# A change to a kernel

A Trainium2 kernel in raw Bass. Each change is traced through the code before it is run; then its result is given, and at the end why.

## The inputs

From the reference program:

~~~python
D_MODEL = 2048
BATCH = 1
SEQ = 256
DEPTH = 1
HEAD_DIM = 64
N_Q_HEADS = 16
N_KV_HEADS = 4
Q_PER_KV = N_Q_HEADS // N_KV_HEADS
ATTN_WIDTH = N_Q_HEADS * HEAD_DIM
KV_WIDTH = N_KV_HEADS * HEAD_DIM
WINDOW = 128
BLOCK = 128
NUM_BUCKETS = 32
MAX_EXACT = NUM_BUCKETS // 2
MAX_DISTANCE = 128
CONV_CHANNELS = D_MODEL // 2
CONV_WIDTH = 31
D_FF = ((8 * D_MODEL + 3 * 256 - 1) // (3 * 256)) * 256
EPS = 1e-6
IN_SIZES = [ATTN_WIDTH, KV_WIDTH, KV_WIDTH, CONV_CHANNELS, CONV_CHANNELS, D_MODEL, D_MODEL]
IN_WIDTH = sum(IN_SIZES)
IN_SPLITS = [int(s) for s in np.cumsum(IN_SIZES)[:-1]]
N_MOD = 6
kernel_name = "hybrid_swa_sink_conformer_conv_gated_block"
_drawn_inputs = setup_inputs
def setup_inputs(seed: int = 0) -> dict:
    key = jax.random.key(seed)
    ks = jax.random.split(key, 24)
    nrm = lambda k, shape, s: jax.random.normal(k, shape, jnp.float32) * s
    d = D_MODEL
    return {
        "x": nrm(ks[0], (BATCH, SEQ, d), 1.0),
        "c": nrm(ks[1], (BATCH, d), 1.0),
        "w_ada": nrm(ks[2], (DEPTH, d, N_MOD * d), 0.5 * d ** -0.5),
        "b_ada": nrm(ks[3], (DEPTH, N_MOD * d), 0.02),
        "norm_mix_g": 1.0 + nrm(ks[4], (DEPTH, d), 0.02),
        "w_in": nrm(ks[5], (DEPTH, d, IN_WIDTH), d ** -0.5),
        "q_norm_g": 1.0 + nrm(ks[6], (DEPTH, HEAD_DIM), 0.02),
        "k_norm_g": 1.0 + nrm(ks[7], (DEPTH, HEAD_DIM), 0.02),
        "attn_sinks": nrm(ks[8], (DEPTH, N_Q_HEADS), 0.5),
        "rel_bias": nrm(ks[9], (NUM_BUCKETS, N_Q_HEADS), 0.5),
        "w_attn_out": nrm(ks[10], (DEPTH, ATTN_WIDTH, d), ATTN_WIDTH ** -0.5),
        "conv_w": nrm(ks[11], (DEPTH, CONV_WIDTH, CONV_CHANNELS), CONV_WIDTH ** -0.5),
        "conv_b": nrm(ks[12], (DEPTH, CONV_CHANNELS), 0.02),
        "conv_ln_g": 1.0 + nrm(ks[13], (DEPTH, CONV_CHANNELS), 0.02),
        "conv_ln_b": nrm(ks[14], (DEPTH, CONV_CHANNELS), 0.02),
        "w_conv_out": nrm(ks[15], (DEPTH, CONV_CHANNELS, d), CONV_CHANNELS ** -0.5),
        "w_mix_out": nrm(ks[16], (DEPTH, d, d), d ** -0.5),
        "norm_ffn_g": 1.0 + nrm(ks[17], (DEPTH, d), 0.02),
        "w_ffn_in": nrm(ks[18], (DEPTH, d, 2 * D_FF), d ** -0.5),
        "w_ffn_out": nrm(ks[19], (DEPTH, D_FF, d), D_FF ** -0.5),
    }
def setup_inputs(seed=0):
    import zlib
    import numpy as np
    out = dict(_drawn_inputs(seed))
    spreads = {}
    factors = {'b_ada': 2.994,
     'norm_mix_g': 8.0,
     'q_norm_g': 8.0,
     'k_norm_g': 8.0,
     'attn_sinks': 139.947,
     'rel_bias': 3.959,
     'conv_b': 8.0,
     'conv_ln_g': 29.52,
     'conv_ln_b': 30.882,
     'norm_ffn_g': 8.0}
    for name, (base, spread) in spreads.items():
        noise = np.random.default_rng([zlib.crc32(name.encode()), seed]).standard_normal(out[name].shape)
        drawn = base * np.exp(spread * noise) if base else spread * noise
        out[name] = __import__('jax').numpy.asarray(drawn.astype(out[name].dtype))
    for name, factor in factors.items():
        out[name] = (out[name] * factor).astype(out[name].dtype)
    return out
~~~

## The kernel

This version passes the check below. Parts that the changes do not touch are left out, as marked.

~~~python
from contextlib import ExitStack
import concourse.bass as bass
from concourse import mybir
f32 = mybir.dt.float32
f32r = mybir.dt.float32r
ALU = mybir.AluOpType
ACT = mybir.ActivationFunctionType
P = 128
D = 2048
TOK = 256
HEAD = 64
HEADS = 16
KV = 4
CONV_W = 31
CONV_C = D // 2
DFF = 5632
EPS = 1e-6
MASKED = -1.0e30
COLS = 512
GT = COLS // P
UK = 2
KT = D // P
AT_T = HEADS * HEAD // P
CT_T = CONV_C // P
FT = DFF // P
RING = 4
LEAD = 3
U_D = KT // UK
U_H = AT_T // UK
U_F = FT // UK
Q0, K0, V0, CA0, CB0, GA0, GC0 = 0, 8, 10, 12, 20, 28, 44
Z_T = 60
N_PROJ = 7
N_GATE = 8
LEAD_ADA = 8
WIDE = 2 * COLS
U_PROJ = 0
U_GATE = U_PROJ + N_PROJ * U_D
U_MERGE = U_GATE + N_GATE * U_D
U_CONV = U_MERGE + 4 * U_H
U_MIX = U_CONV + 4 * U_H
U_FIN = U_MIX + 4 * U_D
U_FOUT = U_FIN + 11 * 2 * U_D
U_END = U_FOUT + 4 * U_F
T_PROJ = 0
T_GATE = T_PROJ + N_PROJ * GT
T_MERGE = T_GATE + N_GATE * GT
T_CONV = T_MERGE + 4 * GT
T_MIX = T_CONV + 4 * GT
T_FIN = T_MIX + 4 * GT
T_FOUT = T_FIN + 11 * 2 * GT
LEAD_U = LEAD_ADA // 2 * U_D
A_PROJ = LEAD_U
A_MERGE = A_PROJ + N_PROJ * U_D
A_CONV = A_MERGE + U_D
A_MIX = A_CONV + KT
A_FOUT = A_MIX + 3 * U_D
SMALL = 9
CLEARS = 6
TAPS = [4, 5, 4, 5, 5, 4, 4, 0]
class Steps:
    def __init__(self, eng, sem):
        self.eng, self.sem, self.n, self.round = eng, sem, 0, 0
    def step(self, ins):
        ins.then_inc(self.sem, 1)
        self.n += 1
    def wait(self, upto=None):
        self.eng.wait_ge(self.sem, self.round + (self.n if upto is None else upto))
    def each(self, rounds, per):
        at = self.n
        with self.eng.Fori(0, rounds) as i:
            self.round = i * per
            yield i
            assert self.n - at == per, f"{self.n - at} steps a round, not {per}"
        self.round = 0
        self.n = at + rounds * per
def hold(eng, sem, value, started):
    eng.wait_ge(started, 1)
    eng.wait_ge(sem, value)
def build(nc, x, w_ada, w_in, vectors, taps, q_norm_g, k_norm_g, attn_sinks, rel_bias, w_attn_out,
          w_conv_out, w_mix_out, w_ffn_in, w_ffn_out, squares, onehot, out):
    toeplitz = nc.dram_tensor("toeplitz_rows", (HEADS, 3 * P), f32, kind="Internal")
    with ExitStack() as ctx:
        base = 1152
        at = {"free": base}
        def place(name, shape, dt=f32, offset=None):
            size = 4
            for s in shape[1:]:
                size *= s
            if offset is None:
                offset = at["free"]
                at["free"] += (size + 31) // 32 * 32
            return nc.alloc_sbuf_tensor_at(name, shape, dt, offset=offset)
        def sem(name):
            return ctx.enter_context(nc.semaphore(name))
# ... lines 96 to 99 left out
        ada = [place(f"ada{s}", [P, UK, COLS]) for s in range(RING)]
# ... lines 101 to 105 left out
        ident, flip, swap, head_mean = (sq4[:, n, :] for n in range(4))
# ... lines 107 to 110 left out
        gain = place("gain", [P, KT])
# ... lines 112 to 119 left out
        qk_g = place("qk_gain", [P, 5])
# ... lines 121 to 126 left out
        stats = place("softmax_stats", [P, 5, 4])
        s_max, s_neg, s_den, s_sink, s_rec = (stats[:, n, :] for n in range(5))
# ... lines 129 to 132 left out
        wide_done = place("wide_acc_done", [P, WIDE], offset=uo)
        acc_done = wide_done[:, COLS:]
        eps = place("eps", [P, 1])
        zo = at["free"]
        z = place("z", [P, Z_T, TOK], offset=zo)
        attn = place("attn_split", [P, CB0 + CT_T, TOK], f32r, offset=zo)
        norm_in, norm_to = z[:, GA0:GA0 + 2, :], z[:, GA0 + 2:GA0 + 4, :]
        xn = place("xn", [P, KT, TOK], offset=zo + GA0 * TOK * 4)
        xtok = place("x_rows", [P, 2, D], offset=zo)
        bo = zo + Z_T * TOK * 4
        bias = place("bias", [P, HEADS, 2 * P], offset=bo)
        conv_sq = place("conv_sq", [P, CT_T, TOK], offset=bo)
        conv = place("conv_split", [P, CT_T, 2, TOK], f32r, offset=bo)
# ... lines 146 to 161 left out
        ps = [ctx.enter_context(nc.psum_tensor(f"ps{b}", [P, 512], f32)) for b in range(8)]
# ... lines 163 to 170 left out
        ada_here = [sem(f"ada_here{s}") for s in range(RING)]
        ada_free = sem("ada_free")
# ... lines 173 to 175 left out
        act_self, dve_self, pool_self = sem("act_self"), sem("dve_self"), sem("pool_self")
# ... lines 177 to 182 left out
        cleared = sem("cleared")
# ... lines 184 to 186 left out
        h_val, h_hi, h_ready = sem("h_val"), sem("h_hi"), sem("h_ready")
        z_out = sem("z_out")
        norm_sq, norm_ms, norm_root, k_ready = (
            sem("norm_sq"), sem("norm_ms"), sem("norm_root"), sem("k_ready"))
        swapped, k_padded, v_t, v_out, cb_sig = (
            sem("swapped"), sem("k_padded"), sem("v_t"), sem("v_out"), sem("cb_sig"))
        q_ready = sem("q_ready")
        now_ready, s_done, neg_ready, exp_ready, rec_ready, p_ready = (
            sem("now_ready"), sem("s_done"), sem("neg_ready"), sem("exp_ready"), sem("rec_ready"),
            sem("p_ready"))
        pt_done, pt_out, o_done, o_hi, o_out = (
            sem("pt_done"), sem("pt_out"), sem("o_done"), sem("o_hi"), sem("o_out"))
        conv_out, mean_sum, centered, csq_ready, var_sum, croot, cnorm, silu_ready, chi, conv_ready = (
# ... lines 200 to 208 left out
        def _(sp):
            def weights(u, w, row, col):
                number, slot = u
                sp.wait_ge(w_split, number + 1)
                sp.dma_start(raw[slot][:, :, :],
                             w[row:row + UK * P, bass.ds(col, COLS)].rearrange("(a p) n -> p a n", p=P)
                             ).then_inc(raw_here[slot], 16)
            def ada_unit(number, slot, row, col):
                sp.wait_ge(ada_free, number + 1)
                sp.dma_start(ada[slot][:, :, :],
                             w_ada[bass.ds(row, UK * P), bass.ds(col, COLS)].rearrange("(a p) n -> p a n", p=P)
                             ).then_inc(ada_here[slot], 16)
            sp.dma_start(rowsT[:, :], vectors).then_inc(c_here, 16)
            for half in range(2):
                with sp.Fori(0, 2) as n:
                    for k in range(U_D):
                        sp.wait_ge(ada_free, n * U_D + (half * LEAD_U // 2 + k + 1))
                        sp.dma_start(wide_ada[k % RING][:, :, :],
                                     w_ada[k * UK * P:(k + 1) * UK * P, bass.ds(n * D + half * WIDE, WIDE)]
                                     .rearrange("(a p) n -> p a n", p=P)).then_inc(ada_here[k % RING], 16)
            for k in range(LEAD):
                weights((U_PROJ + k, k), w_in, k * UK * P, 0)
            with sp.Fori(0, N_PROJ) as g:
                for k in range(U_D):
                    n = k + LEAD
                    weights((g * U_D + (U_PROJ + n), n % RING), w_in, n % U_D * UK * P, (g + n // U_D) * COLS)
                    if k == 0:
                        sp.wait_ge(ada_free, LEAD_U + RING)
                    ada_unit(g * U_D + (A_PROJ + k), k % RING, k * UK * P, g * COLS + LEAD_ADA * COLS)
            for k in range(LEAD, U_D):
# ... lines 239 to 241 left out
                    weights((g * U_D + (U_GATE + k), k % RING), w_in, k * UK * P, g * COLS + N_PROJ * COLS)
            for k in range(4 * U_H):
                weights((U_MERGE + k, k % RING), w_attn_out, k % U_H * UK * P, k // U_H * COLS)
                a = k - LEAD - 1
                if 0 <= a < U_D:
                    ada_unit(A_MERGE + a, a % RING, a * UK * P, 15 * COLS)
            with sp.Fori(0, 4) as g:
                for k in range(U_H):
                    weights((g * U_H + (U_CONV + k), k % RING), w_conv_out, k * UK * P, g * COLS)
                    sp.wait_ge(ada_free, g * 4 + (A_CONV + k + 1))
                    sp.dma_start(ada[k][:, 0, :],
                                 w_ada[bass.ds(g * (4 * P) + k * P, P), 16 * COLS:17 * COLS]
                                 ).then_inc(ada_here[k], 16)
            for k in range(LEAD):
                weights((U_MIX + k, k), w_mix_out, k * UK * P, 0)
            with sp.Fori(0, 3) as g:
                for k in range(U_D):
                    n = k + LEAD
                    weights((g * U_D + (U_MIX + n), n % RING), w_mix_out, n % U_D * UK * P, (g + n // U_D) * COLS)
                    ada_unit(g * U_D + (A_MIX + k), k % RING, k * UK * P, (g + 17) * COLS)
            for k in range(LEAD, U_D):
                weights((U_MIX + 3 * U_D + k, k % RING), w_mix_out, k * UK * P, 3 * COLS)
# ... lines 264 to 277 left out
            for g in range(4):
                sp.wait_ge(rows_ready, 2 * (g + 1))
                sp.dma_start(out[:, g * COLS:(g + 1) * COLS].rearrange("(b p) n -> p b n", p=P),
                             out_rows[g][:, :, :]).then_inc(stored, 16)
            sp.wait_ge(stored, 4 * 16)
        @block.gpsimd
        def _(pool):
            pool.memset(ones[:, :], 1.0).then_inc(cleared, 1)
            pool.memset(eps[:, :], EPS).then_inc(cleared, 1)
            pool.memset(table[:, :], MASKED).then_inc(cleared, 1)
            pool.memset(padded[:, :], 0.0).then_inc(cleared, 1)
            pool.memset(v_now[:, :, :], 0.0).then_inc(cleared, 1)
            pool.memset(kz[:, :, :, :], 0.0).then_inc(cleared, 1)
        @block.scalar
        def _(act):
            def split_high(number, slot, turn):
                act.wait_ge(raw_here[slot], turn)
                act.wait_ge(w_used, number + 1)
                act.activation(w_hi[slot][:, :, :], raw[slot][:, :, :], ACT.Copy).then_inc(hi_ready, 1)
            def ahead(first, k, i=0, per=0):
                n = first + k + LEAD
                if n < U_END:
                    split_high(i * per + n, n % RING, i * (per // RING * 16) + (n // RING + 1) * 16)
            def lows(tile, groups3, used):
                for t in range(GT):
                    if t < GT - 1:
                        act.wait_ge(tile_done, groups3 + (t + 1))
                    else:
                        act.wait_ge(w_used, used)
                    act.wait_ge(bank_free, tile + (t + 3))
                    act.activation(low[t % 2][:, :], ps[t][:, TOK:], ACT.Copy).then_inc(low_ready, 1)
# ... lines 309 to 312 left out
            for n, v in ((0, q_norm_g), (4, k_norm_g)):
                for h in range(2):
                    act.dma_start(qk_g[h * HEAD:(h + 1) * HEAD, n:n + 1], v).then_inc(small_here, 16)
            act.dma_start(sinks[:, :], attn_sinks.broadcast_to([P, HEADS])).then_inc(small_here, 16)
            for b in range(2):
                act.dma_start(xtok[:, b, :], x[b * P:(b + 1) * P, :]).then_inc(x_here, 16)
            act.wait_ge(c_here, 16)
            act.activation(c_col, c_col, ACT.Silu).then_inc(c_ready, 1)
            act.wait_ge(rows_t, 1)
            act.wait_ge(cleared, CLEARS)
            act.activation(table[:, P:2 * P], ps[6][0:HEADS, :P], ACT.Copy).then_inc(table_ready, 1)
            act.wait_ge(table_ready, 1)
            act.dma_start(toeplitz.ap(), table[:, :]).then_inc(table_stored, 16)
# ... lines 326 to 332 left out
            act.wait_ge(sum_ready, 1)
            act.wait_ge(cleared, CLEARS)
            act.activation(rstd[:, :], ps[4][:, :TOK], ACT.Sqrt, bias=eps[:, :], scale=1.0 / D
                           ).then_inc(root_ready, 1)
            for b in range(HEADS // 2):
                act.wait_ge(flipped, b + 1)
                act.activation(bias[:, 2 * b:2 * b + 2, :], ps[5 + b % 2][:, :], ACT.Copy).then_inc(bias_out, 1)
            def high_h(first, t, shift):
                act.wait_ge(h_val, first + t + 1)
                act.activation(hs[:, t, 0, :], xn[:, t, :], ACT.Identity, bias=mod[:, shift + t:shift + t + 1]
                               ).then_inc(h_hi, 1)
# ... lines 344 to 354 left out
            with act.Fori(0, N_PROJ - 2) as g:
                for k in range(U_D - 1):
                    ahead(U_PROJ + 2 * U_D, k, g, U_D)
                    if k == 0:
                        act.activation(norm_in, z[:, bass.ds(g * 2, 2), :], ACT.Square).then_inc(norm_sq, 1)
                    if k == 2:
                        hold(act, norm_ms, g + 1, cleared)
                        act.activation(norm_to, ps[4][:, :], ACT.Sqrt, bias=eps[:, :]).then_inc(norm_root, 1)
                lows(g * GT + (T_PROJ + 2 * GT), g * 3 + 6, g * U_D + (U_PROJ + 3 * U_D + RING))
                ahead(U_PROJ + 2 * U_D, U_D - 1, g, U_D)
            act.wait_ge(v_t, 1)
            act.activation(vt[:, :, :], ps[6][:, :], ACT.Copy).then_inc(v_out, 1)
            act.wait_ge(bank_free, T_GATE + GT)
            act.activation(z[:, CB0:CB0 + CT_T, :], z[:, CB0:CB0 + CT_T, :], ACT.Sigmoid).then_inc(cb_sig, 1)
            act.activation(s_rec, sinks[:, 0:4], ACT.Exp, scale=0.0).then_inc(cb_sig, 1)
            act.wait_ge(v_out, 1)
            act.wait_ge(q_ready, 5)
            with act.Fori(0, N_GATE // 2) as m:
                for h in range(2):
                    u = U_GATE + h * U_D
                    for k in range(U_D - 1):
                        ahead(u, k, m, 2 * U_D)
                        if k == 0:
                            act.activation(taps_now[:, :], conv_wT[:, m * 2 + h, :], ACT.Copy).then_inc(now_ready, 1)
                            act.activation(q_now[:, :], z[:, m * 2 + h, :], ACT.Copy).then_inc(now_ready, 1)
                            act.activation(sink_now[:, :], sinks[:, bass.ds(m * 4 + 2 * h, 2)], ACT.Copy
                                           ).then_inc(now_ready, 1)
                            act.activation(bias_now[:, :, :], bias[:, bass.ds(m * 4 + 2 * h, 2), :], ACT.Copy
                                           ).then_inc(now_ready, 1)
                            act.activation(v_now[:, :, HEAD:2 * HEAD], vt[:, :, bass.ds(m * HEAD, HEAD)],
                                           ACT.Copy).then_inc(now_ready, 1)
                        if k == 3:
                            act.wait_ge(neg_ready, m * 2 + (h + 1))
# ... lines 388 to 400 left out
                            ins.then_inc(p_ready, 1)
                        if k == 6:
                            act.wait_ge(pt_done, m * 2 + (h + 1))
                            for hd in range(2):
                                act.activation(probT[:, hd, :], ps[6 + hd][:, :3 * P], ACT.Copy
                                               ).then_inc(pt_out, 1)
                    hold(act, o_done, m * 2 + (h + 1), cleared)
                    act.activation(attn[:, m * 2 + h, :], ps[4][:, :TOK], ACT.Copy).then_inc(o_hi, 1)
                    lows(m * (2 * GT) + (T_GATE + h * GT), m * 6 + (T_GATE // GT + h) * 3,
                         m * (2 * U_D) + (u + U_D + RING))
                    ahead(u, U_D - 1, m, 2 * U_D)
            for k in range(4 * U_H):
                if k % U_H == U_H - 1:
# ... lines 414 to 433 left out
                if k in (10, 11):
                    for t in range((k - 10) * 4, (k - 9) * 4):
                        act.wait_ge(silu_ready, t + 1)
                        act.activation(conv[:, t, 0, :], z[:, CA0 + t, :], ACT.Copy).then_inc(chi, 1)
                if k >= 12:
                    gate = z[:, GC0 + (k - 12) * GT:GC0 + (k - 11) * GT, :]
                    act.activation(gate, gate, ACT.Sigmoid).then_inc(gate_sig, 1)
            def merged_high(i, at):
                for t in range(GT):
                    hold(act, m_val, i * GT + (at * GT + t + 1), cleared)
                    act.activation(hs[:, i * GT + (at * GT + t), 0, :], val[t][:, :], ACT.Copy).then_inc(m_hi, 1)
            def squares_of(i, at):
                for t in range(GT):
                    hold(act, x2_ready, i * GT + (at * GT + t + 1), cleared)
                    act.activation(val[t][:, :], xT[:, i * GT + (at * GT + t), :], ACT.Square).then_inc(x2_sq, 1)
            def group(u, tile, units, i, at, after=None):
                for k in range(units - 1):
                    ahead(u + at * units, k, i, units)
                    if k == 0 and after:
                        after(i, at - 1)
                lows(i * GT + (tile + at * GT), i * 3 + (tile // GT + at) * 3, i * units + (u + (at + 1) * units + RING))
                ahead(u + at * units, units - 1, i, units)
# ... lines 456 to 490 left out
            def rows(g):
                act.wait_ge(o_t, g + 1)
                for b in range(2):
                    act.activation(out_rows[g][:, b, :], ps[4 + b][:, :], ACT.Copy).then_inc(rows_ready, 1)
# ... lines 495 to 502 left out
        def _(dve):
            me = Steps(dve, dve_self)
            def split_low(number, slot):
                dve.wait_ge(hi_ready, number + 1)
                dve.tensor_tensor(w_lo[slot][:, :, :], raw[slot][:, :, :], w_hi[slot][:, :, :].bitcast(f32),
                                  ALU.subtract).then_inc(w_split, 1)
            def ahead(first, k, i=0, per=0):
                n = first + k + LEAD
                if n < U_END:
                    split_low(i * per + n, n % RING)
            def leave(tile, to):
                for t in range(GT):
                    dve.wait_ge(low_ready, tile + (t + 1))
                    dve.tensor_tensor(to(t), ps[t][:, :TOK], low[t % 2][:, :], ALU.add).then_inc(bank_free, 1)
            def ada_unit(first, k, i=0, per=U_D, slots=ada, acc=acc, done=acc_done):
                n = first + k
                dve.wait_ge(ada_here[n % RING], i * (per // RING * 16) + (n // RING + 1) * 16)
                for a in range(UK):
                    kt = UK * k + a
                    rows = slots[n % RING][:, a, :]
                    to = done if kt == KT - 1 else acc
                    if kt == 0:
                        dve.wait_ge(ada_free, i * per + (n + RING))
                        ins = dve.tensor_scalar(acc[:, :], rows, c_col[:, 0:1], None, ALU.mult)
                    else:
                        if a == 0:
                            dve.wait_ge(ada_free, i * per + (n + RING))
                        else:
                            me.wait()
                        ins = dve.scalar_tensor_tensor(out=to[:, :], in0=rows, scalar=c_col[:, kt:kt + 1],
                                                       in1=acc[:, :], op0=ALU.mult, op1=ALU.add)
                    if a == 0:
                        me.step(ins)
                    else:
                        ins.then_inc(ada_free, 1)
            def mod_out(count, col, tiles=GT):
                dve.wait_ge(mod_sum, count)
                me.step(dve.tensor_tensor(mod[:, bass.ds(col, tiles)], ps[7][:, 0:tiles],
                                          rowsT[:, bass.ds(col + 16, tiles)], ALU.add))
# ... lines 542 to 545 left out
            def h_value(first, t):
                dve.scalar_tensor_tensor(out=xn[:, t, :], in0=xT[:, t, :], scalar=gain[:, t:t + 1],
                                         in1=rstd[:, :], op0=ALU.mult, op1=ALU.mult).then_inc(h_val, 1)
            def h_split(first, t, shift):
                dve.wait_ge(h_val, first + t + 1)
                dve.wait_ge(h_hi, first + t + 1)
                dve.scalar_tensor_tensor(out=hs[:, t, 1, :], in0=xn[:, t, :],
                                         scalar=mod[:, shift + t:shift + t + 1],
                                         in1=hs[:, t, 0, :].bitcast(f32), op0=ALU.add, op1=ALU.subtract
                                         ).then_inc(h_ready, 1)
            def gains(half):
                now = slice(half * KT // 2, (half + 1) * KT // 2)
                me.wait()
                me.step(dve.scalar_tensor_tensor(out=gain[:, now], in0=mod[:, KT + now.start:KT + now.stop],
                                                 scalar=1.0, in1=g_mix[:, now], op0=ALU.add, op1=ALU.mult))
                me.wait()
            for g in range(4):
                for k in range(U_D):
# ... lines 564 to 582 left out
            me.step(dve.tensor_scalar(qk_g[:, 0:1], qk_g[:, 0:1], HEAD ** -0.5, None, ALU.mult))
            me.wait()
            me.step(dve.tensor_copy(qk_g[:, 1:4], qk_g[:, 0:1].broadcast_to([P, 3])))
            mod_out(4, KT + KT // 2, 2 * GT)
# ... lines 587 to 595 left out
            def proj(g, first, norms):
                for k in range(U_D):
                    if k == U_D - 1:
                        leave(g * GT + (T_PROJ + first * GT), lambda t: z[:, g * GT + (first * GT + t), :])
                    if k == 6:
                        mod_out(g + (first + LEAD_ADA // 2 + 1), g * GT + (first + LEAD_ADA - 1) * GT)
                    ahead(U_PROJ + first * U_D, k, g, U_D)
                    ada_unit(A_PROJ + first * U_D, k, g)
                    if norms and k == 3:
                        part = z[:, bass.ds(g * 2, 2), :]
                        dve.wait_ge(norm_root, g + 1)
                        me.step(dve.reciprocal(norm_to, norm_to))
                        me.wait()
                        dve.scalar_tensor_tensor(out=part, in0=part, scalar=qk_g[:, bass.ds(g, 1)], in1=norm_to,
                                                 op0=ALU.mult, op1=ALU.mult).then_inc(q_ready, 1)
            for g in me.each(2, U_D + 1):
                proj(g, 0, False)
            for g in me.each(N_PROJ - 2, U_D + 2):
                proj(g, 2, True)
            dve.wait_ge(swapped, 1)
            dve.wait_ge(q_ready, 5)
            sw = ps[5][:, :].rearrange("p (t n) -> p t n", n=TOK)
            dve.tensor_copy(kz[0:HEAD, 0, 0:KV:2, :], z[0:HEAD, K0:V0, :])
            dve.tensor_copy(kz[0:HEAD, 0, 1:KV:2, :], sw[0:HEAD, :, :])
            dve.tensor_copy(kz[HEAD:P, 1, 1:KV:2, :], z[HEAD:P, K0:V0, :])
            dve.tensor_copy(kz[HEAD:P, 1, 0:KV:2, :], sw[HEAD:P, :, :]).then_inc(k_padded, 1)
            mod_out(LEAD_ADA // 2 + N_PROJ + 1, (LEAD_ADA + N_PROJ - 1) * GT)
            dve.wait_ge(cb_sig, 2)
            per = 2 * (1 + CONV_W + 3 + 1)
            for m in me.each(N_GATE // 2, per):
                for h in range(2):
# ... lines 627 to 629 left out
                    for k in range(U_D):
                        if k == U_D - 1:
                            leave(m * (2 * GT) + (T_GATE + h * GT),
                                  lambda t: z[:, m * (2 * GT) + (GA0 + h * GT + t), :])
                            dve.wait_ge(o_hi, m * 2 + (h + 1))
                            dve.tensor_tensor(attn[:, m * 2 + (CB0 + h), :], ps[4][:, :TOK],
                                              attn[:, m * 2 + h, :].bitcast(f32), ALU.subtract).then_inc(o_out, 1)
                        ahead(u, k, m, 2 * U_D)
                        if k == 0:
                            me.step(dve.tensor_tensor(padded[:, CONV_W - 1:], z[:, m * 2 + (CA0 + h), :],
                                                      z[:, m * 2 + (CB0 + h), :], ALU.mult))
                            dve.wait_ge(now_ready, m * 10 + (5 * h + 5))
                        if k == 2:
                            dve.wait_ge(s_done, m * 2 + (h + 1))
# ... lines 644 to 651 left out
                            me.step(ins)
                            me.wait()
                            me.step(dve.tensor_scalar(s_neg, s_max, -1.0, None, ALU.mult))
                            me.wait()
                            dve.tensor_tensor(s_sink.rearrange("p (h b) -> p h b", b=2),
                                              s_neg.rearrange("p (h b) -> p h b", b=2),
                                              sink_now[:, :, None].broadcast_to([P, 2, 2]), ALU.add
                                              ).then_inc(neg_ready, 1)
                        if k == 4:
                            dve.wait_ge(exp_ready, m * 2 + (h + 1))
                            me.step(dve.tensor_tensor(s_den, s_den, s_sink, ALU.add))
                            me.wait()
                            dve.reciprocal(s_rec, s_den).then_inc(rec_ready, 1)
                        if k == 0:
                            glu = me.n
                            last = [glu, glu]
                        for tap in range(sum(TAPS[:k]), sum(TAPS[:k + 1])):
                            odd = tap % 2
                            now, of = padded[:, tap:tap + TOK], conv_acc[:, odd, :]
                            me.wait(last[odd])
                            if tap == 0:
                                ins = dve.tensor_scalar(of, now, taps_now[:, 0:1], taps_now[:, CONV_W:CONV_W + 1],
# ... lines 674 to 680 left out
                            last[odd] = me.n
                    me.wait()
                    dve.tensor_tensor(z[:, m * 2 + (CA0 + h), :], conv_acc[:, 0, :], conv_acc[:, 1, :], ALU.add
                                      ).then_inc(conv_out, 1)
            wide = z[:, CA0:CA0 + CT_T, :]
            def gated(g):
                dve.wait_ge(gate_sig, g + 1)
                for t in range(GT):
                    ga = z[:, GA0 + g * GT + t, :]
                    dve.wait_ge(bank_free, T_MERGE + g * GT + (t + 1 + GT))
                    me.step(dve.tensor_tensor(ga, val[t][:, :], ga, ALU.mult))
            for k in range(4 * U_H):
                if k % U_H == U_H - 1:
                    me.wait()
                    leave(T_MERGE + k // U_H * GT, lambda t: val[t][:, :])
                if k and k % U_H == 0:
# ... lines 697 to 702 left out
                if k == 2:
                    dve.wait_ge(mean_sum, 1)
                    me.step(dve.tensor_scalar(usum[:, :], ps[4][:, :TOK], 1.0 / CONV_C, None, ALU.mult))
                    me.wait()
                    dve.tensor_tensor(wide, wide, usum[:, None, :].broadcast_to([P, CT_T, TOK]), ALU.subtract
                                      ).then_inc(centered, 1)
# ... lines 709 to 723 left out
            def merged(i, at):
                for t in range(GT):
                    tile = i * GT + (at * GT + t)
                    dve.wait_ge(bank_free, tile + (T_CONV + 1 + GT))
                    me.step(dve.tensor_tensor(val[t][:, :], val[t][:, :], z[:, tile + GC0, :], ALU.mult))
                me.wait()
                for t in range(GT):
                    tile = i * GT + (at * GT + t)
                    dve.tensor_tensor(val[t][:, :], val[t][:, :], z[:, tile + GA0, :], ALU.add).then_inc(m_val, 1)
            def merged_low(i, at):
                for t in range(GT):
                    tile = i * GT + (at * GT + t)
                    dve.wait_ge(m_hi, tile + 1)
                    dve.tensor_tensor(hs[:, tile, 1, :], val[t][:, :], hs[:, tile, 0, :].bitcast(f32),
                                      ALU.subtract).then_inc(m_ready, 1)
# ... lines 739 to 761 left out
            def residual(i, at):
                for t in range(GT):
                    tile = i * GT + (at * GT + t)
                    xt = xT[:, tile, :]
                    dve.wait_ge(bank_free, tile + (T_MIX + 1 + GT))
                    dve.scalar_tensor_tensor(out=xt, in0=val[t][:, :], scalar=mod[:, bass.ds(tile + 2 * KT, 1)],
                                             in1=xt, op0=ALU.mult, op1=ALU.add).then_inc(x2_ready, 1)
            def sum_squares(i, at):
                for t in range(GT):
                    dve.wait_ge(x2_sq, i * GT + (at * GT + t + 1))
                    me.wait()
                    me.step(dve.tensor_tensor(usum[:, :], usum[:, :], val[t][:, :], ALU.add))
# ... lines 774 to 852 left out
        def _(pe):
            def unit(first, k, of, tile, moving, i=0, per=0, ready=None):
                n = first + k
                if ready:
                    pe.wait_ge(ready[0], ready[1] + UK * (k + 1))
                pe.wait_ge(w_split, i * per + (n + 1 + RING))
                for t in range(GT):
                    if k == 0:
                        pe.wait_ge(bank_free, tile + (t + 1))
                    for a in range(UK):
                        w = slice(t * P, (t + 1) * P)
                        both = moving(UK * k + a)
                        pe.matmul(ps[t][:, :], w_hi[n % RING][:, a, w], both, start=(k == 0 and a == 0), stop=False)
                        mm = pe.matmul(ps[t][:, :TOK], w_lo[n % RING][:, a, w], both[:, 0, :], start=False,
                                       stop=(k == of - 1 and a == UK - 1))
                    if k == of - 1 and t < GT - 1:
                        mm.then_inc(tile_done, 1)
                mm.then_inc(w_used, 1)
            def ada_sum(used, what, tiles=GT):
                pe.wait_ge(ada_free, used)
                for t in range(tiles):
                    mm = pe.matmul(ps[7][:, t:t + 1], what[:, t * P:(t + 1) * P], ones[:, 0:1], start=True, stop=True)
                mm.then_inc(mod_sum, 1)
            def h_tile(kt):
                return hs[:, kt, :, :]
            def attn_tile(kt):
                return attn[:, kt:kt + CB0 + 1:CB0, :]
            def conv_tile(kt):
                return conv[:, kt, :, :]
            def hid_tile(kt):
                return hid[:, kt, :, :]
            pe.wait_ge(small_here, SMALL * 16)
            pe.matmul(ps[6][0:HEADS, :P], rel[:, :], buckets[:, :], start=True, stop=True).then_inc(rows_t, 1)
            pe.wait_ge(x_here, 32)
            for b in range(KT // 2):
# ... lines 888 to 894 left out
                tr.then_inc(xt_done, 1)
            pe.wait_ge(cleared, CLEARS)
            for t in range(KT):
                if t % 2 == 0:
                    pe.wait_ge(xsq_ready, t // 2 + 1)
                mm = pe.matmul(ps[4][:, :TOK], ones[:, :], xsq[:, t, :], start=(t == 0), stop=(t == KT - 1))
            mm.then_inc(sum_ready, 1)
            pe.wait_ge(bias_here, 16)
            for b in range(HEADS // 2):
# ... lines 904 to 909 left out
            def proj(g, first, norms):
                for k in range(U_D):
                    if k == 5:
                        ada_sum(g * U_D + (A_PROJ + first * U_D + RING), acc_done)
                    if norms and k == 1:
                        pe.wait_ge(norm_sq, g + 1)
                        pe.matmul(ps[4][:, :], head_mean, norm_in, start=True, stop=True).then_inc(norm_ms, 1)
                    unit(U_PROJ + first * U_D, k, U_D, g * GT + (T_PROJ + first * GT), h_tile, g, U_D,
                         (h_ready, 0) if first == 0 else None)
            with pe.Fori(0, 2) as g:
                proj(g, 0, False)
            with pe.Fori(0, N_PROJ - 2) as g:
                proj(g, 2, True)
            for b in range(2):
                for t in range(2):
                    tr = pe.transpose(ps[6][:, (2 * b + t) * P:(2 * b + t + 1) * P], z[:, V0 + t, b * P:(b + 1) * P],
                                      ident)
            tr.then_inc(v_t, 1)
            pe.wait_ge(q_ready, 5)
            pe.matmul(ps[5][:, :], swap, z[:, K0:V0, :], start=True, stop=True).then_inc(swapped, 1)
            ada_sum(A_MERGE + RING, acc_done)
            with pe.Fori(0, N_GATE // 2) as m:
                for h in range(2):
                    n = m * 2 + (h + 1)
                    u, tile = U_GATE + h * U_D, m * (2 * GT) + (T_GATE + h * GT)
                    for k in range(U_D):
                        if k == 1:
# ... lines 937 to 939 left out
                            for hd in range(2):
                                pe.matmul(ps[4 + hd][:, 0:P], q_now[:, 0:P], kz[:, hd, m, 0:P], start=True, stop=True)
                                mm = pe.matmul(ps[4 + hd][:, P:3 * P], q_now[:, P:2 * P], kz[:, hd, m, :], start=True,
                                               stop=True)
                            mm.then_inc(s_done, 1)
                        if k == 6:
                            pe.wait_ge(p_ready, n)
# ... lines 947 to 951 left out
                        if k == 7:
                            pe.wait_ge(pt_out, n * 2)
                            for b, parts in enumerate((((0, 0),), ((1, 0), (2, 1)))):
                                last = (1, parts[-1])
                                for hd in range(2):
                                    for c, keys in parts:
                                        v = v_now[:, keys, HEAD:3 * HEAD] if hd == 0 else v_now[:, keys, 0:2 * HEAD]
                                        mm = pe.matmul(ps[4][:, b * P:(b + 1) * P], v, probT[:, hd, c * P:(c + 1) * P],
                                                       start=(hd == 0 and (c, keys) == parts[0]),
                                                       stop=((hd, (c, keys)) == last))
                            mm.then_inc(o_done, 1)
                        unit(u, k, U_D, tile, h_tile, m, 2 * U_D)
            for k in range(4 * U_H):
                if k == 2:
                    pe.wait_ge(conv_out, CT_T)
                    pe.wait_ge(o_out, HEADS // 2 + 1)
                    for t in range(CT_T):
                        mm = pe.matmul(ps[4][:, :TOK], ones[:, :], z[:, CA0 + t, :], start=(t == 0),
                                       stop=(t == CT_T - 1))
                    mm.then_inc(mean_sum, 1)
                if k == 6:
                    pe.wait_ge(csq_ready, 1)
# ... lines 974 to 985 left out
            def mix(g):
                for k in range(U_D):
                    if k == 2:
                        ada_sum(g * U_D + (A_MIX + RING), acc_done)
                    unit(U_MIX, k, U_D, g * GT + T_MIX, h_tile, g, U_D, (m_ready, 0))
# ... lines 991 to 999 left out
            def to_rows(n):
                pe.wait_ge(o_val, n)
                for b in range(2):
                    for t in range(GT):
                        tr = pe.transpose(ps[4 + b][:, t * P:(t + 1) * P], out_t[:, t, b * P:(b + 1) * P], ident)
                tr.then_inc(o_t, 1)
# ... lines 1006 to 1015 left out
def kernel(x, c, w_ada, b_ada, norm_mix_g, w_in, q_norm_g, k_norm_g, attn_sinks, rel_bias, w_attn_out,
# ... lines 1017 to 1045 left out
    args = {name: nc.dram_tensor(f"in_{name}", a.shape, mybir.dt.from_np(a.dtype), kind="ExternalInput").ap()
            for name, a in arrays.items()}
    out = nc.dram_tensor("out", (TOK, D), f32, kind="ExternalOutput").ap()
# ... lines 1049 to 1052 left out
~~~

## The check

Each version is built for the chip and then run in the instruction-level simulator with its race detector on. The run must end, and the outputs must be finite and agree with the reference within bounds. A version can fail by a data race, a semaphore race, a deadlock, NaN or inf, wrong values, a read of memory that it has not written, or a refusal by the build. The simulator fills memory that was never written with NaN and refuses most reads of bytes that still belong to an earlier tile. The race detector takes semaphore waits and drains, with what follows from them, as order. Queue order serves between TensorE's matmuls and transposes, except in the row-tile case below; on another engine it does not order a compute instruction's write after an earlier compute instruction's read, whatever the distance. It also counts as data races, when nothing orders them, two engines on one PSUM bank and 32-partition quadrant, reads included; two matmuls from different row tiles of one tiling mode into one bank and quadrant; and two Pool instructions in which different Q7 cores both read or both write the same 16 partitions, the cores being counted from each operand's start partition. A wait on an engine's compute instruction covers its earlier compute instructions. Most reads of SBUF or PSUM bytes last written under another tensor's name are refused, padding included.

## Change 1, to the kernel above

~~~diff
--- before.py
+++ after.py
@@ -136,7 +136,9 @@
         zo = at["free"]
         z = place("z", [P, Z_T, TOK], offset=zo)
         attn = place("attn_split", [P, CB0 + CT_T, TOK], f32r, offset=zo)
-        norm_in, norm_to = z[:, GA0:GA0 + 2, :], z[:, GA0 + 2:GA0 + 4, :]
+        norm_in = z[:, GA0:GA0 + 2, :]
+        rms_rows = z[:, GA0 + 2:GA0 + 4, :].rearrange("p t n -> p (t n)")
+        rms = stats[:, 0:2, :]
         xn = place("xn", [P, KT, TOK], offset=zo + GA0 * TOK * 4)
         xtok = place("x_rows", [P, 2, D], offset=zo)
         bo = zo + Z_T * TOK * 4
@@ -190,7 +192,8 @@
             sem("norm_sq"), sem("norm_ms"), sem("norm_root"), sem("k_ready"))
         swapped, k_padded, v_t, v_out, cb_sig = (
             sem("swapped"), sem("k_padded"), sem("v_t"), sem("v_out"), sem("cb_sig"))
-        q_ready = sem("q_ready")
+        q_ready, norm_rec, norm_wide = sem("q_ready"), sem("norm_rec"), sem("norm_wide")
+        norm_rows = sem("norm_rows")
         now_ready, s_done, neg_ready, exp_ready, rec_ready, p_ready = (
             sem("now_ready"), sem("s_done"), sem("neg_ready"), sem("exp_ready"), sem("rec_ready"),
             sem("p_ready"))
@@ -245,15 +248,22 @@
                 a = k - LEAD - 1
                 if 0 <= a < U_D:
                     ada_unit(A_MERGE + a, a % RING, a * UK * P, 15 * COLS)
-            with sp.Fori(0, 4) as g:
+            def late_ada(g, k):
+                sp.wait_ge(ada_free, g * 4 + (A_CONV + k + 1))
+                sp.dma_start(ada[k][:, 0, :], w_ada[bass.ds((g * 4 + k) * P, P), 16 * COLS:17 * COLS]
+                             ).then_inc(ada_here[k], 16)
+            for k in range(LEAD):
+                weights((U_CONV + k, k), w_conv_out, k * UK * P, 0)
+            with sp.Fori(0, 3) as g:
                 for k in range(U_H):
-                    weights((g * U_H + (U_CONV + k), k % RING), w_conv_out, k * UK * P, g * COLS)
-                    sp.wait_ge(ada_free, g * 4 + (A_CONV + k + 1))
-                    sp.dma_start(ada[k][:, 0, :],
-                                 w_ada[bass.ds(g * (4 * P) + k * P, P), 16 * COLS:17 * COLS]
-                                 ).then_inc(ada_here[k], 16)
+                    n = k + LEAD
+                    weights((g * U_H + (U_CONV + n), n % RING), w_conv_out, n % U_H * UK * P, (g + n // U_H) * COLS)
+                    late_ada(g, k)
+            weights((U_CONV + 3 * U_H + LEAD, LEAD), w_conv_out, LEAD * UK * P, 3 * COLS)
+            late_ada(3, 0)
             for k in range(LEAD):
                 weights((U_MIX + k, k), w_mix_out, k * UK * P, 0)
+                late_ada(3, k + 1)
             with sp.Fori(0, 3) as g:
                 for k in range(U_D):
                     n = k + LEAD
@@ -359,7 +369,13 @@
                         act.activation(norm_in, z[:, bass.ds(g * 2, 2), :], ACT.Square).then_inc(norm_sq, 1)
                     if k == 2:
                         hold(act, norm_ms, g + 1, cleared)
-                        act.activation(norm_to, ps[4][:, :], ACT.Sqrt, bias=eps[:, :]).then_inc(norm_root, 1)
+                        act.activation(rms, ps[4][:, 0:8].rearrange("p (n h) -> p n h", h=4), ACT.Sqrt,
+                                       bias=eps[:, :]).then_inc(norm_root, 1)
+                    if k == 4:
+                        hold(act, norm_rec, g + 1, cleared)
+                        act.activation(rms_rows.rearrange("p (n e) -> p n e", e=HEAD),
+                                       rms.rearrange("p t n -> p (t n)")[:, :, None].broadcast_to([P, 8, HEAD]),
+                                       ACT.Copy).then_inc(norm_rows, 1)
                 lows(g * GT + (T_PROJ + 2 * GT), g * 3 + 6, g * U_D + (U_PROJ + 3 * U_D + RING))
                 ahead(U_PROJ + 2 * U_D, U_D - 1, g, U_D)
             act.wait_ge(v_t, 1)
@@ -368,12 +384,13 @@
             act.activation(z[:, CB0:CB0 + CT_T, :], z[:, CB0:CB0 + CT_T, :], ACT.Sigmoid).then_inc(cb_sig, 1)
             act.activation(s_rec, sinks[:, 0:4], ACT.Exp, scale=0.0).then_inc(cb_sig, 1)
             act.wait_ge(v_out, 1)
-            act.wait_ge(q_ready, 5)
+            act.wait_ge(q_ready, 1)
             with act.Fori(0, N_GATE // 2) as m:
                 for h in range(2):
                     u = U_GATE + h * U_D
                     for k in range(U_D - 1):
-                        ahead(u, k, m, 2 * U_D)
+                        if k not in (0, 3, 5, 6):
+                            ahead(u, k, m, 2 * U_D)
                         if k == 0:
                             act.activation(taps_now[:, :], conv_wT[:, m * 2 + h, :], ACT.Copy).then_inc(now_ready, 1)
                             act.activation(q_now[:, :], z[:, m * 2 + h, :], ACT.Copy).then_inc(now_ready, 1)
@@ -404,6 +421,8 @@
                             for hd in range(2):
                                 act.activation(probT[:, hd, :], ps[6 + hd][:, :3 * P], ACT.Copy
                                                ).then_inc(pt_out, 1)
+                        if k in (0, 3, 5, 6):
+                            ahead(u, k, m, 2 * U_D)
                     hold(act, o_done, m * 2 + (h + 1), cleared)
                     act.activation(attn[:, m * 2 + h, :], ps[4][:, :TOK], ACT.Copy).then_inc(o_hi, 1)
                     lows(m * (2 * GT) + (T_GATE + h * GT), m * 6 + (T_GATE // GT + h) * 3,
@@ -602,18 +621,21 @@
                     ahead(U_PROJ + first * U_D, k, g, U_D)
                     ada_unit(A_PROJ + first * U_D, k, g)
                     if norms and k == 3:
+                        dve.wait_ge(norm_root, g + 1)
+                        dve.reciprocal(rms, rms).then_inc(norm_rec, 1)
+                    if norms and k == 6:
                         part = z[:, bass.ds(g * 2, 2), :]
-                        dve.wait_ge(norm_root, g + 1)
-                        me.step(dve.reciprocal(norm_to, norm_to))
-                        me.wait()
-                        dve.scalar_tensor_tensor(out=part, in0=part, scalar=qk_g[:, bass.ds(g, 1)], in1=norm_to,
-                                                 op0=ALU.mult, op1=ALU.mult).then_inc(q_ready, 1)
+                        dve.wait_ge(norm_wide, g + 1)
+                        me.step(dve.scalar_tensor_tensor(
+                            out=part, in0=part, scalar=qk_g[:, bass.ds(g, 1)],
+                            in1=ps[4][:, :].rearrange("p (t n) -> p t n", n=TOK), op0=ALU.mult, op1=ALU.mult))
             for g in me.each(2, U_D + 1):
                 proj(g, 0, False)
             for g in me.each(N_PROJ - 2, U_D + 2):
                 proj(g, 2, True)
+            me.wait()
+            dve.memset(s_rec, 0.0).then_inc(q_ready, 1)
             dve.wait_ge(swapped, 1)
-            dve.wait_ge(q_ready, 5)
             sw = ps[5][:, :].rearrange("p (t n) -> p t n", n=TOK)
             dve.tensor_copy(kz[0:HEAD, 0, 0:KV:2, :], z[0:HEAD, K0:V0, :])
             dve.tensor_copy(kz[0:HEAD, 0, 1:KV:2, :], sw[0:HEAD, :, :])
@@ -634,7 +656,8 @@
                             dve.wait_ge(o_hi, m * 2 + (h + 1))
                             dve.tensor_tensor(attn[:, m * 2 + (CB0 + h), :], ps[4][:, :TOK],
                                               attn[:, m * 2 + h, :].bitcast(f32), ALU.subtract).then_inc(o_out, 1)
-                        ahead(u, k, m, 2 * U_D)
+                        if k not in (2, 4):
+                            ahead(u, k, m, 2 * U_D)
                         if k == 0:
                             me.step(dve.tensor_tensor(padded[:, CONV_W - 1:], z[:, m * 2 + (CA0 + h), :],
                                                       z[:, m * 2 + (CB0 + h), :], ALU.mult))
@@ -662,6 +685,8 @@
                             me.step(dve.tensor_tensor(s_den, s_den, s_sink, ALU.add))
                             me.wait()
                             dve.reciprocal(s_rec, s_den).then_inc(rec_ready, 1)
+                        if k in (2, 4):
+                            ahead(u, k, m, 2 * U_D)
                         if k == 0:
                             glu = me.n
                             last = [glu, glu]
@@ -913,7 +938,18 @@
                         ada_sum(g * U_D + (A_PROJ + first * U_D + RING), acc_done)
                     if norms and k == 1:
                         pe.wait_ge(norm_sq, g + 1)
-                        pe.matmul(ps[4][:, :], head_mean, norm_in, start=True, stop=True).then_inc(norm_ms, 1)
+                        for t in range(2):
+                            for b in range(2):
+                                mm = pe.matmul(ps[4][:, 4 * t + 2 * b:4 * t + 2 * b + 2], norm_in[:, t, b * P:(b + 1) * P],
+                                               head_mean[:, 0:P:HEAD], start=True, stop=True)
+                        mm.then_inc(norm_ms, 1)
+                    if norms and k == 5:
+                        pe.wait_ge(norm_rows, g + 1)
+                        for t in range(2):
+                            for b in range(2):
+                                c = (2 * t + b) * P
+                                mm = pe.matmul(ps[4][:, c:c + P], rms_rows[:, c:c + P], ident, start=True, stop=True)
+                        mm.then_inc(norm_wide, 1)
                     unit(U_PROJ + first * U_D, k, U_D, g * GT + (T_PROJ + first * GT), h_tile, g, U_D,
                          (h_ready, 0) if first == 0 else None)
             with pe.Fori(0, 2) as g:
@@ -925,7 +961,7 @@
                     tr = pe.transpose(ps[6][:, (2 * b + t) * P:(2 * b + t + 1) * P], z[:, V0 + t, b * P:(b + 1) * P],
                                       ident)
             tr.then_inc(v_t, 1)
-            pe.wait_ge(q_ready, 5)
+            pe.wait_ge(q_ready, 1)
             pe.matmul(ps[5][:, :], swap, z[:, K0:V0, :], start=True, stop=True).then_inc(swapped, 1)
             ada_sum(A_MERGE + RING, acc_done)
             with pe.Fori(0, N_GATE // 2) as m:
~~~

### Trace

1. Hunks in order.
 - `norm_to` is dropped. `rms_rows` is z tiles GA0+2..3 flattened to [P,512], and `rms` is `stats[:, 0:2, :]`, the bytes of `s_max` and `s_neg`.
 - New semaphores are `norm_rec`, `norm_wide` and `norm_rows`. `q_ready` now counts 1 instead of 5.
 - SP: conv weights are issued LEAD units ahead, with `late_ada` behind them.
 - ACT projection: Sqrt of `ps[4][:, 0:8]` into `rms`, and a broadcast Copy into `rms_rows`.
 - ACT gate loop: `ahead` moves behind the softmax work at k = 0, 3, 5, 6.
 - DVE: reciprocal of `rms` at k=3, and at k=6 a product that reads `ps[4]`. After the loops come `me.wait()` and `dve.memset(s_rec, 0.0)` with `q_ready`.
 - DVE gate loop: `ahead` moves later at k = 2, 4.
 - PE: four 2-column matmuls into `ps[4]` at k=1, four matmuls with `ident` at k=5, and the new `q_ready` value.

2. Do the norm shapes and values hold? `norm_in[:, t, b*P:(b+1)*P]` as stationary operand and `head_mean[:, 0:P:HEAD]` as moving give [128 tokens, 2 heads] at columns 4t+2b, so columns 0..7 are written in full. ACT splits them as (n h) with h=4 into [P,2,4]. `rms_rows` column n*64+e with n = 4t+2b+head is t*256 + b*128 + head*64 + e. At k=5, `rms_rows[:, c:c+P]` transposed by `ident` puts row head*64+e and the tokens at column (2t+b)*128, which is the (t n) layout that DVE reads. Each matmul starts its own region and none accumulates afterwards, so clearing bits in the bank costs nothing. The product has one PSUM tensor input, which the Trainium skill allows for VectorE (two would not be).

3. Is bank 4 handed over in order? At g=0: PE writes and raises `norm_ms` to 1, ACT reads after `hold(act, norm_ms, g + 1, cleared)`, and DVE inverts after `norm_root`. ACT copies after `norm_rec`, PE overwrites after `pe.wait_ge(norm_rows, g + 1)`, and DVE reads after `norm_wide`. At g=1, PE's k=1 write must follow DVE's k=6 read. ACT's `lows` at g=0 waits `bank_free` at 8+3+3 = 14. Four of those are the initial increments, so ten tiles have left, two of them from this round's `leave` at k=7, behind the product. ACT's next Square, and through `norm_sq` the PE write, follow it. The same arithmetic carries through g=4, where the value is 30.

4. Can `rms` or `rms_rows` be overwritten too early? ACT rewrites `rms` at g+1, k=2, after reading it at g, k=4. PE waited on that read's `norm_rows` before it could raise the next `norm_ms`, which ACT holds on. PE's read of `rms_rows` precedes the next `norm_ms` on PE, and ACT's next write is behind that wait. Both reuses are ordered.

5. Do the DVE step counts agree? A norms round has eight steps from `ada_unit`, one from `mod_out` and one from the product: 10 = U_D + 2. The reciprocal takes no step but is waited on through ACT and PE. After five rounds `me.wait()` covers every product, so `q_ready` at 1 does cover all of them.

6. Who else touches `s_rec` near the new memset? DVE, after the fifth round:
 `me.wait()`
 `dve.memset(s_rec, 0.0).then_inc(q_ready, 1)`
 ACT, after its own loop:
 `act.wait_ge(v_t, 1)`
 `act.wait_ge(bank_free, T_GATE + GT)`
 `act.activation(s_rec, sinks[:, 0:4], ACT.Exp, scale=0.0).then_inc(cb_sig, 1)`
 `act.wait_ge(v_out, 1)`
 `act.wait_ge(q_ready, 1)`
 Both write the same 16 bytes on 128 partitions, `stats[:, 4, :]`, from two engines.

7. Does a wait place the memset before the Exp? `bank_free` at T_GATE+GT = 28+4 = 32 is the four initial increments plus 28 tiles. The last comes from `leave` in g=4 at k=7, t=3. After that DVE still runs `ahead`, `ada_unit`, `me.wait()` and only then the memset, so 32 says nothing about it. `v_t` comes from PE transposes issued before PE's own `q_ready` wait. ACT's `q_ready` wait stands after the Exp. No path leads that way.

8. Does a wait place the Exp before the memset? DVE's last waits ahead of it are: `ahead` at k=7, which needs the high split issued inside ACT's loop, before the Exp; `ada_here` from SP and `ada_free` in `ada_unit`; and `me.wait()` on its own steps. `dve.wait_ge(cb_sig, 2)`, which would cover the Exp, comes only after the memset, the kz copies and a `mod_out`. No path leads that way either. The large Sigmoid ahead of the Exp probably makes the memset land first in time, but that is timing, not a semaphore. The Trainium skill's overview says engines run in parallel and synchronize only through semaphores. The two writes are unordered on every schedule.

9. Could left-out lines close it? The stretches of ACT from its projection loop to the Exp and of DVE from `proj` to the memset are printed without a gap. Program order there is fixed, so no unseen line stands between.

10. Remaining places, briefly.
 - Gate loop: ACT at k=3 waits `neg_ready`, which DVE gives at k=2 before its moved `ahead`. DVE at k=4 waits `exp_ready`, after DVE's k=3 `ahead` that needs ACT's k=3 `ahead`, issued behind the exps; ACT does not wait on DVE in between. PE at k=6 needs `p_ready` and units up to 5, whose split comes from DVE's k=2. No cycle appears.
 - SP: `late_ada` covers 0..11 in the loop, then 12 and 13..15; weights cover units 0..2, 3..14 and then 15. The slots and columns agree. The consumer `conv_group` is left out, so its order is not judged.
 - The first `s_max` write follows `norm_wide`, hence ACT's reads of `rms`.

11. Weighing: the norm rewrite is consistent in shape, bank handover and counts. The fault is the marker memset added to carry `q_ready`: its target `s_rec` is also the target of ACT's dummy Exp, and neither write waits for the other. Their values are overwritten before use, so results would not show it, but a detector going by semaphore order should report a write-write data race. The forecast is a failure by data race on `softmax_stats`.

Verdict before the run: it fails with a data race (chance of passing: 6 in 100).

### Result

The version failed with a data race.

~~~text
RaceCondition: Single-core race (core 0)
WRITE(softmax_stats_94) without proper synchronization with prior op WRITE(softmax_stats_94) which is Activation instruction #161, but this WRITE is only synchronized with Activation instructions through #158.
Prior Instruction I-1782 : ACT Activation out=[dt.float32@softmax_stats_94_set+16:[[20, 128], [1, 4]]] in=[dt.float32@sinks_88_set:[[16, 128], [1, 4]], 0, 0, 0] func=ActivationFunctionType.Exp  update:S[cb_sig]++1
Current Instruction I-3849 : DVE Memset wait:S[dve_self]>=109 out=[dt.float32@softmax_stats_94_set+16:[[20, 128], [1, 4]]] mode=Const constant=0  update:S[q_ready]++1
~~~

## Trying a fix

Steps 6 to 8 found this. I-1782 is ACT's Exp raising `cb_sig`, I-3849 DVE's memset raising `q_ready`, both at `softmax_stats`+16; the memset is synchronized only through #158, not #161. A repair can order the pair: `q_ready` awaited before the Exp keeps the marker.

~~~diff
--- before.py
+++ after.py
@@ -383,7 +383,7 @@
             act.wait_ge(bank_free, T_GATE + GT)
             act.activation(z[:, CB0:CB0 + CT_T, :], z[:, CB0:CB0 + CT_T, :], ACT.Sigmoid).then_inc(cb_sig, 1)
+            act.wait_ge(q_ready, 1)
             act.activation(s_rec, sinks[:, 0:4], ACT.Exp, scale=0.0).then_inc(cb_sig, 1)
             act.wait_ge(v_out, 1)
-            act.wait_ge(q_ready, 1)
             with act.Fori(0, N_GATE // 2) as m:
                 for h in range(2):
~~~

The Exp now follows the memset through `q_ready`. DVE reaches the memset without needing the Exp: its last `ahead` uses a split that ACT issues inside its loop, and `cb_sig` is awaited only later, so no cycle forms. The later `s_rec` write stays behind `cb_sig` at 2. The moved `ahead` calls look covered by the waits in `lows`. The remaining risk is a second fault in the reordered SP conv loads, whose consumer is left out. Chance of passing: 85 in 100.

The patched version passed the check.

The run confirms that the pair on `s_rec` is ordered and that no second fault was hidden; the patched version was not run on a chip. The patch cures the fault and keeps every hunk. It gives up only the freedom of the Exp to run before DVE's marker; ACT waited for `q_ready` two lines later anyway. Moving `dve.wait_ge(cb_sig, 2)` ahead of the memset, in place of this patch, would order the pair too; with both, each engine would wait for the other. No run tested the SP hunk alone.

## Why change 1 failed

Two engines' writes of the same bytes need a wait between them, in either direction; the message reports such a pair without proper synchronization. Before the change `q_ready` rode on the DVE product in `proj`, which does not touch `s_rec`, and DVE's printed writes of `s_rec` stood behind its `cb_sig` wait.

On a chip the two engines do run unordered, but both values look dead: `dve.reciprocal(s_rec, s_den).then_inc(rec_ready, 1)` rewrites `s_rec` after `cb_sig`, and the printed lines show no earlier reader. Harm is therefore unlikely; not run.

The trace in hindsight. The forecast was right, by the right cause. Steps 6 to 8 decided it: both writers of `s_rec`, and no wait in either direction. Step 7's 32 recounts as 4 initial increments plus 28 tiles. Step 5's ten steps a round give 2·9 + 5·10 = 68 for the projection rounds. Step 8's side guess, that the Sigmoid makes the memset land first, is not borne out: the message takes the Exp as the prior op and the memset as the current one. Step 8 itself set that aside as timing, and the missing order is what was reported. Step 10 left the consumer of the SP conv loads unjudged, since its lines are not printed; the patched version keeps that SP rewrite and passed.

To carry over. When a small write is added on one engine only to carry a semaphore increment, list every engine's write and read of its target, its own and dummy activations included, and find a wait or an explicit drain that orders each pair.
